# A change to a kernel

A Trainium2 kernel in raw Bass. Each change is traced through the code before it is run; then its result is given, and at the end why.

## The inputs

From the reference program:

~~~python
D_MODEL = 2048
BATCH = 1
SEQ = 128
DEPTH = 2
DEC_BATCH = 1
DEC_SEQ = 128
PAST_LEN = 128
GRID_W = 64
HEAD_DIM = 64
BLK = 128
A_HEADS = 8
A_KV_HEADS = 2
A_GROUP = A_HEADS // A_KV_HEADS
WIN = 128
DIFF_HEADS = 4
DIFF_V_DIM = 2 * HEAD_DIM
NA_HEADS = 8
NA_ROWS = 8
NA_COLS = 16
F_GROUPS = 4
F_GROUP_W = 128
N_BRANCH = 4
BR_W = A_HEADS * HEAD_DIM
IN_W = A_HEADS * HEAD_DIM + 2 * A_KV_HEADS * HEAD_DIM + 2 * DIFF_HEADS * 2 * HEAD_DIM + DIFF_HEADS * DIFF_V_DIM + 3 * NA_HEADS * HEAD_DIM + F_GROUPS * F_GROUP_W
N_GROUPS = 4
EXP_PER_GROUP = 4
N_EXPERTS = N_GROUPS * EXP_PER_GROUP
TOP_K = 2
D_EXPERT = 256
ROPE_BASE = 10000.0
EPS = 1e-6
NEG = -1e30
kernel_name = 'hybrid_diffusion_prefix_trunk_step'
F32 = jnp.float32
_drawn_inputs = setup_inputs
def setup_inputs(seed: int = 0) -> dict:
    key = jax.random.key(seed)
    ks = iter(jax.random.split(key, 40))
    def nrm(shape, scale=1.0):
        return jax.random.normal(next(ks), shape, F32) * scale
    D = D_MODEL
    return {
        'x_prompt': nrm((BATCH, SEQ, D)),
        'x_sample': nrm((DEC_BATCH, DEC_SEQ, D)),
        'cache_attn_k': nrm((DEC_BATCH, DEPTH, PAST_LEN, A_KV_HEADS, HEAD_DIM)),
        'cache_attn_v': nrm((DEC_BATCH, DEPTH, PAST_LEN, A_KV_HEADS, HEAD_DIM)),
        'cache_diff_k': nrm((DEC_BATCH, DEPTH, PAST_LEN, DIFF_HEADS, 2, HEAD_DIM)),
        'cache_diff_v': nrm((DEC_BATCH, DEPTH, PAST_LEN, DIFF_HEADS, DIFF_V_DIM)),
        'cache_na_k': nrm((DEC_BATCH, DEPTH, PAST_LEN, NA_HEADS, HEAD_DIM)),
        'cache_na_v': nrm((DEC_BATCH, DEPTH, PAST_LEN, NA_HEADS, HEAD_DIM)),
        'c': nrm((DEC_BATCH, D)),
        'c_ctx': nrm((D,)),
        'w_mod': nrm((DEPTH, D, 6 * D), D ** -0.5),
        'b_mod': nrm((DEPTH, 6 * D), 0.01),
        'norm1_g': 1.0 + nrm((DEPTH, D), 0.05),
        'w_in': nrm((DEPTH, D, IN_W), D ** -0.5),
        'attn_sink': nrm((DEPTH, A_HEADS)),
        'diff_lambda': nrm((DEPTH, 4, HEAD_DIM), 0.1),
        'diff_sub_g': 1.0 + nrm((DEPTH, DIFF_V_DIM), 0.05),
        'na_rpb': nrm((DEPTH, NA_HEADS, 2 * NA_ROWS - 1, 2 * NA_COLS - 1), 0.1),
        'w_branch': nrm((DEPTH, N_BRANCH, BR_W, D), BR_W ** -0.5),
        'w_gate': nrm((DEPTH, D, N_BRANCH * D), D ** -0.5),
        'b_gate': nrm((DEPTH, N_BRANCH * D), 0.01),
        'w_out': nrm((DEPTH, D, D), D ** -0.5),
        'norm2_g': 1.0 + nrm((DEPTH, D), 0.05),
        'w_router_group': nrm((DEPTH, D, N_GROUPS), D ** -0.5),
        'b_router_group': nrm((DEPTH, N_GROUPS), 0.01),
        'w_router_expert': nrm((DEPTH, D, N_EXPERTS), D ** -0.5),
        'b_router_expert': nrm((DEPTH, N_EXPERTS), 0.01),
        'w_exp_gate': nrm((DEPTH, N_EXPERTS, D, D_EXPERT), D ** -0.5),
        'w_exp_up': nrm((DEPTH, N_EXPERTS, D, D_EXPERT), D ** -0.5),
        'w_exp_down': nrm((DEPTH, N_EXPERTS, D_EXPERT, D), D_EXPERT ** -0.5),
        'final_g': 1.0 + nrm((D,), 0.05),
    }
def setup_inputs(seed=0):
    import zlib
    import numpy as np
    out = dict(_drawn_inputs(seed))
    spreads = {}
    factors = {'b_gate': 3.48,
     'b_router_group': 3.093,
     'attn_sink': 8.0,
     'na_rpb': 2.879,
     'b_router_expert': 3.01}
    for name, (base, spread) in spreads.items():
        noise = np.random.default_rng([zlib.crc32(name.encode()), seed]).standard_normal(out[name].shape)
        drawn = base * np.exp(spread * noise) if base else spread * noise
        out[name] = __import__('jax').numpy.asarray(drawn.astype(out[name].dtype))
    for name, factor in factors.items():
        out[name] = (out[name] * factor).astype(out[name].dtype)
    return out
~~~

## The kernel

This version passes the check below. Parts that the changes do not touch are left out, as marked.

~~~python
import math
from contextlib import ExitStack
import numpy as np
import concourse.bass as bass
from concourse import mybir
F32 = mybir.dt.float32
F32R = mybir.dt.float32r
U32 = mybir.dt.uint32
I32 = mybir.dt.int32
ALU = mybir.AluOpType
ACT = mybir.ActivationFunctionType
AX = mybir.AxisListType
P = 128
TILES = 2
PROMPT, SAMPLE = 0, 1
COLS = 512
KB = 4
RAW_SLOTS = 4
SPLIT_SLOTS = 2
MOD_SLOTS = 4
HALF = 2
HALVES = KB // HALF
HD = 64
EPS = 1e-6
GRID_W = 64
NA_ROWS, NA_COLS = 8, 16
PAD_W = 128
def need(engine, semaphore, count):
    if not (isinstance(count, int) and count <= 0):
        engine.wait_ge(semaphore, count)
class Cursor:
    def __init__(self):
        self.at = {}
        self.loop = None
        self.first = False
    def next(self, name):
        k = self.at.get(name, 0)
        self.at[name] = k + 1
        if self.loop is None:
            return k
        register, first, start, rates = self.loop
        return (register - first) * rates.get(name, 0) + k
    def done(self, name):
        k = self.next(name)
        self.at[name] -= 1
        return k
    def parity(self, name, slots):
        return self.at.get(name, 0) % slots
    def rounds(self, engine, count, body, left_out=None):
        start = dict(self.at)
        self.first = True
        body(0)
        self.first = False
# ... lines 54 to 68 left out
def shape_constants():
# ... lines 70 to 76 left out
    fourier = np.concatenate([np.cos(w), np.sin(w)], 1).astype(np.float32)
    ident = np.eye(P, dtype=np.float32)
    back = t // GRID_W * GRID_W + GRID_W - 1 - t % GRID_W
# ... lines 80 to 90 left out
    which = np.tile(np.arange(16, dtype=np.float32), (P, 1))
# ... lines 92 to 97 left out
    places, at = {}, 0
# ... lines 99 to 102 left out
def trunk(nc, io, places, sizes):
    D = io["x_prompt"].shape[2]
    DEPTH = io["attn_sink"].shape[0]
    NK = D // P
    NE, DE, IN_W = sizes
    NCH = D // COLS
    MODS = 6 * D // COLS
# ... lines 110 to 122 stand in the diff
    AQ, AK, AV, BQ, BK, BV, CQ, CK, CV, FF = 0, 512, 640, 768, 1280, 1792, 2304, 2816, 3328, 3840
    IN_CHUNKS = IN_W // COLS
    IN_REST = IN_W - IN_CHUNKS * COLS
    GROUP_N = 4
    PER = NE // GROUP_N
# ... lines 128 to 133 left out
    with ExitStack() as ctx:
        spot = [(nc.sbuf_base + 31) // 32 * 32]
        def place(name, shape, dtype=F32, at=None):
            size = 4 * int(np.prod(shape[1:]))
            where = spot[0] if at is None else at
            t = nc.alloc_sbuf_tensor_at(name, shape, dtype, offset=where)
            if at is None:
                spot[0] += (size + 31) // 32 * 32
            return t
# ... lines 143 to 152 left out
        win_low = place("win_low", [P, NK, P], F32R, at=spot[0] - 8192)
        region = spot[0]
        br_high = place("br_high", [P, NK, TILES, P], F32R)
        br_low = place("br_low", [P, NK, TILES, P], F32R)
# ... lines 157 to 163 stand in the diff
        gate_row = place("gate_row", [P, TILES, D], at=mix)
        mixer_row = place("mixer_row", [P, TILES, D], at=region + 40960)
        merged_t_high = place("merged_t_high", [P, KB, TILES, P], F32R, at=region + 57344)
        merged_t_low = place("merged_t_low", [P, KB, TILES, P], F32R, at=region + 61440)
# ... lines 168 to 172 left out
        ones_at = spot[0] - 8192
        sig = place("sig", [P, TILES, COLS], at=spot[0] - 8192)
        prod = place("prod", [P, TILES, COLS], at=spot[0] - 4096)
        p_t = place("p_t", [P, 8, P])
# ... lines 177 to 182 stand in the diff
        lam_in = place("lam_in", [P, 4, HD], at=spot[0] - 2048)
        cache_a = place("cache_a", [P, 2, 128], at=spot[0] - 1024)
        mod_sums = place("mod_sums", [P, COLS])
        const = place("const", [P, places["order"][0] + 2])
        pick = place("pick", [36, 4, P], F32R)
        mod = place("mod", [P, 2, MODS * 4, 2])
        gains = place("gains", [P, 2 * DEPTH, NK])
        scale_t = place("scale_t", [P, NK, TILES])
        cond = place("cond", [P, NK, 32])
        sub_g = place("sub_g", [P, DEPTH])
        sinks = place("sinks", [P, DEPTH, A_H])
        small = place("small", [P, 128])
        spans = place("spans", [P, 2, NE], I32, at=spot[0] - 256)
# ... lines 196 to 211 left out
        sum_sq, rstd = small[:, 0:2], small[:, 2:4]
        lam_sum, lam_exp, lam = small[:, 4:6], small[:, 6:8], small[:, 8:9]
        top = small[:, 16:24]
        neg_top = small[:, 24:32]
# ... lines 216 to 227 stand in the diff
        back_banks = (turn_banks, (banks[4], mod_bank))
        def sem(name):
            return ctx.enter_context(nc.semaphore(name))
        raw_in = [sem(f"raw_in{i}") for i in range(RAW_SLOTS)]
        high_ready, unit_used = sem("high_ready"), sem("unit_used")
# ... lines 233 to 238 stand in the diff
        pick_in, pick_ready, vectors_in = sem("pick_in"), sem("pick_ready"), sem("vectors_in")
        bg_in, bg_clear, bg_high, bg_ready = sem("bg_in"), sem("bg_clear"), sem("bg_high"), sem("bg_ready")
        squares, mean_ready, root_ready, normed_ready = sem("squares"), sem("mean_ready"), sem("root_ready"), sem("normed_ready")
        norm_turned, norm_full, norm_high, norm_low = sem("norm_turned"), sem("norm_full"), sem("norm_high"), sem("norm_low")
        roped = sem("roped")
        cache_a_in, cache_bc_in, hankel_in, lam_in_s, router_in = sem("cache_a_in"), sem("cache_bc_in"), sem("hankel_in"), sem("lam_in_s"), sem("router_in")
        lam_sum_ready, lam_exp_ready = sem("lam_sum_ready"), sem("lam_exp_ready")
        hankel_ready = sem("hankel_ready")
        f_first, f_copied, f_second = sem("f_first"), sem("f_copied"), sem("f_second")
        qk_turned, qk_ready = sem("qk_turned"), sem("qk_ready")
        scored, top_ready, exp_ready, weights_ready = sem("scored"), sem("top_ready"), sem("exp_ready"), sem("weights_ready")
        p_turned, p_ready, pv_done, out_high, out_low = sem("p_turned"), sem("p_ready"), sem("pv_done"), sem("out_high"), sem("out_low")
        sub_squares, sub_mean, sub_root, sub_ready, sub_turned = sem("sub_squares"), sem("sub_mean"), sem("sub_root"), sem("sub_ready"), sem("sub_turned")
        row_summed, row_ready = sem("row_summed"), sem("row_ready")
        merged_turned, merged_high, merged_low = sem("merged_turned"), sem("merged_high"), sem("merged_low")
        routed, route_top, route_exp, comb_ready = sem("routed"), sem("route_top"), sem("route_exp"), sem("comb_ready")
        gate_diag_ready, mixer_diag_ready = sem("gate_diag_ready"), sem("mixer_diag_ready")
        final_in, final_scaled, out_stored, cache_stored = sem("final_in"), sem("final_scaled"), sem("out_stored"), sem("cache_stored")
        x_ready = sem("x_ready")
        numbers_in, keys_ready, keys_spread, sort_ready = sem("numbers_in"), sem("keys_ready"), sem("keys_spread"), sem("sort_ready")
# ... lines 259 to 278 left out
        GROUPS = [(j, b, t, g) for j, (b, t) in enumerate(jobs()) for g in range(2)]
        NG = len(GROUPS)
# ... lines 281 to 289 left out
        def unit(name, i):
            return io[name][bass.ds(i, 1)].rearrange("a p (k n) -> p (a k) n", k=KB)
        block = ctx.enter_context(nc.Block())
        @block.sync
        def _(sp):
            at = Cursor()
            def load(src, width=COLS):
                slot = at.parity("unit", RAW_SLOTS)
                at.next("unit")
                need(sp, low_ready[slot], at.next(f"in{slot}") * HALVES)
                sp.dma_start(raw_w[:, slot, :, 0:width], src).then_inc(raw_in[slot], 16)
            def load_mod(l, c):
                for j in range(UPC):
# ... lines 303 to 308 stand in the diff
                    load_mod(l, c)
            sp.dma_start(const[:, :], io["const"]).then_inc(start_in, 16)
# ... lines 311 to 331 left out
            for l in range(DEPTH):
# ... lines 333 to 347 left out
                                         src).then_inc(hankel_in, 16)
                def w_in_pair(i):
# ... lines 350 to 357 stand in the diff
                def mixers():
                    beside = mod_stage(l, "fourier") + mod_stage(l, "attention")
                    load_mods(beside[:1])
                    sp.wait_ge(chunk_read, LAYER_CHUNKS * l + IN_CHUNKS + 1)
                    for name, a, n in (("new_attn_k", AK, 128), ("new_attn_v", AV, 128), ("new_diff_k", BK, 512),
                                       ("new_diff_v", BV, 512), ("new_na_k", CK, 512), ("new_na_v", CV, 512)):
# ... lines 364 to 370 stand in the diff
                    sp.dma_start(cache_bc[:, 1, :], io["cache_na_v"][0, l].rearrange("s h d -> s (h d)")).then_inc(cache_bc_in, 16)
                    load_mods(beside[early:])
                def gates(n):
# ... lines 374 to 379 stand in the diff
                                mixers()
                                sp.wait_ge(bg_clear, l + 1)
                            need(sp, bg_ready, r)
                            for row in (0, 32):
# ... lines 384 to 399 stand in the diff
                def routing():
                    sp.dma_start(numbers[:, :], io["numbers"]).then_inc(numbers_in, 16)
                    load_mods(mod_stage(l, "norm") + mod_stage(l, "turn back"))
                def experts(i):
                    for h in range(2):
                        for j in range(UPC):
                            slot = at.parity("unit", RAW_SLOTS)
                            at.next("unit")
                            need(sp, low_ready[slot], at.next(f"in{slot}") * HALVES)
                            sp.dma_start(raw_w[:, slot, :, :], unit("w_exp_gate_up", (i * 2 + h + l * NE) * UPC + j)).then_inc(raw_in[slot], 16)
# ... lines 410 to 424 left out
        def _(act):
            at = Cursor()
            def split_high(width=COLS):
                slot, part = at.parity("unit", RAW_SLOTS), at.parity("unit", SPLIT_SLOTS)
# ... lines 429 to 431 left out
                for h in range(HALVES):
                    need(act, unit_used, (u - SPLIT_SLOTS) * HALVES + h + 1)
                    ks = slice(h * HALF, (h + 1) * HALF)
                    act.activation(high_w[:, part, ks, 0:width], raw_w[:, slot, ks, 0:width], ACT.Copy).then_inc(high_ready, 1)
            def split_early(half):
                if half == 0:
                    act.wait_ge(raw_in[at.parity("unit", RAW_SLOTS)], at.done(f"in{at.parity('unit', RAW_SLOTS)}") * 16 + 16)
                slot, part, u = at.parity("unit", RAW_SLOTS), at.parity("unit", SPLIT_SLOTS), at.done("unit")
                act.wait_ge(unit_used, (u - SPLIT_SLOTS) * HALVES + half + 1)
                ks = slice(half * HALF, (half + 1) * HALF)
# ... lines 442 to 454 left out
            def norm():
# ... lines 456 to 466 left out
            for l in range(DEPTH):
# ... lines 468 to 675 left out
                def window_piece(j, first):
                    at.next("window")
                    if first is not None:
                        act.wait_ge(unit_used, (at.done("unit") - UPC + 1) * HALVES)
                        ks = slice(j * KB, (j + 1) * KB)
# ... lines 681 to 716 left out
                def sorted_out(pair, after):
                    n = at.next("sorted_out")
                    act.wait_ge(unit_used, (at.done("unit") - after) * HALVES)
# ... lines 720 to 736 left out
            act.wait_ge(added, NCH * DEPTH)
            root_mean_square()
# ... lines 739 to 745 stand in the diff
                    dve.wait_ge(high_ready, u * HALVES + h + 1)
# ... lines 747 to 752 stand in the diff
                ks = slice(half * HALF, (half + 1) * HALF)
                dve.tensor_tensor(low_w[:, part, ks, :], raw_w[:, slot, ks, :], high_w[:, part, ks, :].bitcast(F32),
                                  ALU.subtract).then_inc(low_ready[slot], 1)
                if half == HALVES - 1:
                    at.next("unit")
            def mod_copy():
                m = at.next("mod_copy")
                dve.wait_ge(mod_used, m * UPC + UPC)
                need(dve, mod_turned, m)
                dve.tensor_copy(mod_sums[:, :], mod_bank[:, :]).then_inc(mod_copied, 1)
            def mod_store(layer, c):
                m = at.next("mod_store")
                dve.wait_ge(mod_turned, m + 1)
# ... lines 766 to 776 stand in the diff
                dve.tensor_scalar(sum_sq, sum_sq, 1.0 / D, EPS, ALU.mult, ALU.add)
                dve.drain()
                dve.reciprocal(rstd, sum_sq).then_inc(mean_ready, 1)
                dve.wait_ge(root_ready, n + 1)
            def norm(l, which, mod_units=0):
# ... lines 782 to 793 left out
                def scaled(t):
                    dve.tensor_scalar(normed[:, t, :], x[:, t, :], rstd[:, t:t + 1], None, ALU.mult).then_inc(normed_ready, 1)
# ... lines 796 to 821 left out
            dve.tensor_tensor(cond[:, :, 0:2].rearrange("p k w -> p w k"),
                              mod_bank[:, 0:2 * NK].rearrange("p (w k) -> p w k", w=2),
                              sig[:, 0, 0:2 * NK].rearrange("p (w k) -> p w k", w=2), ALU.mult).then_inc(cond_ready, 1)
# ... lines 825 to 829 left out
            at.at["mod_unit"] = UPC * FIRST
            dve.wait_ge(vectors_in, 16 * 4 * DEPTH)
            for l in range(DEPTH):
                dve.tensor_scalar(sub_g[:, l:l + 1], sub_g[:, l:l + 1], 1.0 - LAM[l], None, ALU.mult)
# ... lines 834 to 841 stand in the diff
                for j in range(UPC):
                    split_low(IN_REST)
# ... lines 844 to 846 left out
                for a, n in ((AQ, 10), (BQ, 16)):
                    pair = proj[:, SAMPLE, a:a + n * HD].rearrange("p (h x y f) -> p h x y f", x=2, y=2, f=HD // 4)
                    one, two = pair[:, :, :, 0, :], pair[:, :, :, 1, :]
# ... lines 850 to 859 left out
                    dve.tensor_tensor(two, two, u, ALU.add).then_inc(roped, 1)
# ... lines 861 to 865 left out
                dve.tensor_reduce(lam_sum, quad[:, :, 0, :], AX.X, ALU.add).then_inc(lam_sum_ready, 1)
                dve.wait_ge(hankel_in, 64 * (l + 1))
                dve.tensor_tensor(hankel[:, :, :], hankel[:, :, :], mask.unsqueeze(1).broadcast_to([P, C_H, P]), ALU.add).then_inc(hankel_ready, 1)
                def out_rest(first, step, t, source, scale=None):
                    n = at.next("out")
                    dve.wait_ge(out_high, n + 1)
                    s = slice(first, first + step * (source.shape[1] - 1) + 1, step)
                    if scale is None:
                        done = dve.tensor_tensor(br_low[:, s, t, :], source, br_high[:, s, t, :].bitcast(F32), ALU.subtract)
                    else:
# ... lines 876 to 886 stand in the diff
                dve.drain()
                dve.tensor_scalar(lam, lam, LAM[l], None, ALU.add)
                def tops(G):
                    j, b, t, g = GROUPS[G]
                    w, k = P * keys(t), 4 * (G % 2)
                    dve.wait_ge(scored, NG * l + G + 1)
                    for h in range(2):
                        bank, _ = score_row(G, h, t)
# ... lines 895 to 902 left out
                    dve.tensor_scalar(neg_top[:, k:k + 4], top[:, k:k + 4], -1.0, None, ALU.mult).then_inc(top_ready, 1)
                def weights(G):
# ... lines 905 to 923 left out
                    else:
                        done = dve.tensor_tensor(e, e, rsum[:, k:k + 4].unsqueeze(2).broadcast_to([P, 4, w]), ALU.mult)
                    done.then_inc(weights_ready, 1)
                tops(0)
                for G, (j, b, t, g) in enumerate(GROUPS):
# ... lines 929 to 935 stand in the diff
                    elif g == 1:
# ... lines 937 to 942 left out
                        dve.tensor_tensor(e_buf[:, G % 2, 0:512].rearrange("p (h n) -> p h n", n=P),
                                          banks[4][:, :].rearrange("p (h n) -> p h n", n=P),
                                          sub_rstd.unsqueeze(2).broadcast_to([P, B_H, P]), ALU.mult).then_inc(sub_ready, 1)
                        out_rest(4, 1, t, banks[4][:, :].rearrange("p (k n) -> p k n", n=P), scale=sub_g[:, l:l + 1])
                    mod_step(0)
                def merge(pair, b, n, after):
# ... lines 949 to 953 left out
                    dve.wait_ge(unit_used, (at.done("unit") - after) * HALVES)
# ... lines 955 to 965 left out
                def add_to_x(m, after):
# ... lines 967 to 969 left out
                    dve.wait_ge(unit_used, (at.done("unit") - after) * HALVES)
# ... lines 971 to 974 left out
                    dve.tensor_tensor(x[:, :, cols], x[:, :, cols], prod[:, :, :], ALU.add).then_inc(chunk_read, 1)
                def merged_rest():
                    for t in range(TILES):
# ... lines 978 to 989 stand in the diff
                                dve.wait_ge(bg_high, r + 1)
                                dve.tensor_tensor(bg_split[32:36, :], bg_raw[32:36, :], bg_split[32:36, :].bitcast(F32), ALU.subtract).then_inc(bg_ready, 1)
                            if j == 1 and later and (b != 2 or at.first):
# ... lines 993 to 999 stand in the diff
                            merge(proj_pair(1), 1, n, 2)
                            dve.wait_ge(row_ready, 2 * ROWS * l + ROWS)
                            split_low()
# ... lines 1003 to 1011 left out
                split_low()
                add_to_x(0, 2)
                split_low()
# ... lines 1015 to 1020 stand in the diff
                norm(l, 1, len(mod_stage(l, "norm")) * UPC // (2 * KB))
# ... lines 1022 to 1036 left out
                dve.tensor_scalar(route[:, :, 41:42], picked[:, :, 0:1], -1.0, None, ALU.mult).then_inc(route_top, 1)
# ... lines 1038 to 1040 left out
                    dve.tensor_scalar(groups_of[:, t, 0:4], constant("which")[:, 0:4], route[:, t, 40:41], None, ALU.is_equal)
                    done = dve.tensor_scalar(groups_of[:, t, 4:9], constant("which")[:, 0:5], route[:, t, 40:41], None, ALU.is_gt)
# ... lines 1043 to 1058 left out
                count, one_window, first = ranks[:, 96:100], ranks[:, 100:104], ranks[:, 104:108]
# ... lines 1060 to 1094 left out
                    dve.tensor_scalar(comb[:, t, :], constant("which"), route[:, t, 44:45], route[:, t, 46:47], ALU.is_equal, ALU.mult)
                    dve.tensor_scalar(route[:, t, 48:64], constant("which"), route[:, t, 45:46], route[:, t, 47:48], ALU.is_equal, ALU.mult)
# ... lines 1097 to 1130 left out
                def window_piece(j, first):
                    n = at.next("window")
                    if first is not None:
                        dve.wait_ge(window_high, n + 1)
                        ks = slice(j * KB, (j + 1) * KB)
# ... lines 1136 to 1205 left out
        def _(pe):
            at = Cursor()
            def chunk(highs, lows, first_block, blocks, width=COLS, bias=None):
                pair = at.parity("chunk", 2)
                need(pe, chunk_read, at.next("chunk") - 1)
                for j in range(blocks // KB):
                    part, slot = at.parity("unit", SPLIT_SLOTS), at.parity("unit", RAW_SLOTS)
# ... lines 1213 to 1229 left out
            def mod_units(units):
                for _ in range(units):
                    slot, j = at.parity("mod_unit", MOD_SLOTS), at.parity("mod_unit", UPC)
                    at.next("mod_unit")
                    if j == 0:
                        need(pe, mod_stored, at.next("mod_chunk"))
                    pe.wait_ge(mod_in[slot], at.next(f"mod_in{slot}") * 16 + 16)
                    for k in range(KB):
                        done = pe.matmul(mod_bank[32 * k:32 * k + 32, :], cond[:, j * KB + k, :], mod_w[:, slot, k, :],
                                         start=j == 0, stop=j == UPC - 1)
                    done.then_inc(mod_used, 1)
            def mod_turn():
                pe.wait_ge(mod_copied, at.next("mod_turn") + 1)
                for k in range(4):
# ... lines 1244 to 1252 stand in the diff
                t, g = i // KB, i % KB
                for k in range(g * KB, (g + 1) * KB):
                    done = pe.matmul(banks[4][:, t * 32:t * 32 + 20], by_token_t[:, k, t, :], router_raw[:, k, :], start=k == 0, stop=k == NK - 1)
                return done
            def norm(mods=0, routes=False):
                for i in range(2 * KB):
                    t, g = i // KB, i % KB
                    n = at.next("norm_group")
                    if g == 0:
                        pe.wait_ge(normed_ready, at.next("norm") + 1)
# ... lines 1263 to 1278 left out
            turn(mod_bank, 224, normed[0:4 * NK, 0, 3 * P:4 * P], 4 * NK).then_inc(start_turned, 1)
# ... lines 1280 to 1285 left out
            for l in range(DEPTH):
                norm()
                pe.wait_ge(norm_low, 2 * KB * (l + 1))
                def w_in_pair(i):
                    for h in range(2):
# ... lines 1291 to 1296 stand in the diff
                    need(pe, f_copied, n)
                    for g in range(4):
# ... lines 1299 to 1301 left out
                    mod_step(UPC)
                    pe.wait_ge(f_copied, n + 1)
                    need(pe, out_low, at.next("out"))
# ... lines 1305 to 1312 stand in the diff
                    if b == "A":
                        srcs = [row[:, AQ + i * P:AQ + (i + 1) * P] for i in range(5)]
# ... lines 1315 to 1335 left out
                def scores(G):
# ... lines 1337 to 1340 left out
                    for r, (q, k, half, head) in enumerate(heads(b, g)):
                        rows = slice(half * HD, (half + 1) * HD)
                        bank, c = score_row(G, r, t)
# ... lines 1344 to 1365 left out
                def values(G):
# ... lines 1367 to 1374 left out
                    for r in ((0, 2) if b == "B" else range(4)):
                        head = rows[r][3]
                        a, width = value_cols(b, head)
                        vals = [v[:, a:a + width] for v in ((old, new) if t == SAMPLE else (new,))]
                        for i, v in enumerate(vals):
# ... lines 1380 to 1382 left out
                            else:
                                half, slot = head % 2, (head // 4 if b == "A" else r // 2)
                                done = pe.matmul(banks[4][half * HD:(half + 1) * HD, slot * P:(slot + 1) * P], v, p_t[:, n, :], **ends)
                            n += 1
                    done.then_inc(pv_done, 1)
                    if b == "B" and g == 1:
                        pe.wait_ge(sub_ready, at.next("sub") + 1)
                        for h in range(B_H):
# ... lines 1391 to 1404 stand in the diff
                        turn_qk(j + 1)
                pe.wait_ge(out_low, at.done("out"))
# ... lines 1407 to 1411 left out
                def mixer_row_product(i):
                    pe.wait_ge(mixer_diag_ready, ROWS * l + i + 1)
                    need(pe, row_ready, 2 * ROWS * l + i - 1)
                    pe.matmul(turn_banks[i % 2][:, :], ones[:, :], diag[:, i % 2, :], start=True, stop=True).then_inc(row_summed, 1)
# ... lines 1416 to 1422 left out
                def w_out():
                    pe.wait_ge(merged_low, at.done("merged"))
# ... lines 1425 to 1438 left out
                at.rounds(pe, NCH, gates, {n: k for n, k in W_OUT_SLOTS.items() if n[:2] != "in"} | {"chunk": NCH, "merged": TILES})
# ... lines 1440 to 1445 stand in the diff
                mod_step(0)
# ... lines 1447 to 1503 left out
                def of_windows(count, body):
                    start = dict(at.at)
                    def own(*windows):
# ... lines 1507 to 1520 left out
                def expert_chunk(turned_bank, piece, row, windows):
                    pair = at.parity("chunk", 2)
                    need(pe, chunk_read, at.next("chunk") - 1)
                    for j in range(UPC):
# ... lines 1525 to 1532 left out
                        part, slot = at.parity("unit", SPLIT_SLOTS), at.parity("unit", RAW_SLOTS)
# ... lines 1534 to 1550 left out
                def experts(g):
                    for h in range(PER):
                        count = pe.value_load(spans[0:1, 1, bass.ds(g * PER + h, 1)], min_val=0, max_val=2 * P)
# ... lines 1554 to 1567 left out
                def down_units(pair, g, windows):
                    for unit in (2 * g, 2 * g + 1):
                        part, slot = at.parity("unit", SPLIT_SLOTS), at.parity("unit", RAW_SLOTS)
# ... lines 1571 to 1593 left out
                def back(out, g, sorted_chunks):
# ... lines 1595 to 1607 left out
                back(back_banks[1], GROUP_N - 1, at.done("chunk"))
        @block.gpsimd
# ... lines 1610 to 1616 stand in the diff
                    need(pool, row_summed, 2 * ROWS * l + i - 1 if i > 1 else 0)
                    for k in range(KB):
# ... lines 1619 to 1622 left out
                pool.wait_ge(mod_stored, MOD_ORDER.index((l, MODS - 1)) + 1)
# ... lines 1624 to 1630 left out
def kernel(**inputs):
# ... lines 1632 to 1640 left out
    def units(name, w):
# ... lines 1642 to 1669 left out
~~~

## The check

Each version is built for the chip and then run in the instruction-level simulator with its race detector on. The run must end, and the outputs must be finite and agree with the reference within bounds. A version can fail by a data race, a semaphore race, a deadlock, NaN or inf, wrong values, a read of memory that it has not written, or a refusal by the build. The simulator fills memory that was never written with NaN and refuses most reads of bytes that still belong to an earlier tile.

## Change 1, to the kernel above

~~~diff
--- before.py
+++ after.py
@@ -110,13 +110,14 @@
     UPC = NK // KB
     FIRST = 2 * D // COLS
     def mod_stage(l, stage):
-        spans = {"fourier": [(l, FIRST, FIRST + 2)], "attention": [(l, FIRST + 2, MODS - 2)]}
+        spans = {"fourier": [(l, 2 * FIRST, 2 * FIRST + 2)], "attention": [(l, 2 * FIRST + 2, MODS)]}
         if l + 1 < DEPTH:
-            spans = {"fourier": [(l, FIRST, FIRST + 4)], "attention": [(l, FIRST + 4, MODS)],
-                     "norm": [(l + 1, 0, FIRST - 4)], "turn back": [(l + 1, FIRST - 4, FIRST)]}
-        else:
-            spans |= {"norm": [(l, MODS - 2, MODS)]}
+            spans = {"fourier": [(l, 2 * FIRST, 2 * FIRST + 3)], "attention": [(l, 2 * FIRST + 3, MODS), (l + 1, 0, 4)],
+                     "norm": [(l + 1, 4, FIRST)]}
         return [(m, c) for m, a, b in spans.get(stage, []) for c in range(a, b)]
+    DENSE = FIRST // 2
+    IN_MODS, GATE_MODS = FIRST, FIRST + DENSE
+    DENSE_IN, DENSE_LAYER = DENSE * UPC, 3 * DENSE * UPC
     STAGES = ("fourier", "attention", "norm", "turn back")
     MOD_ORDER = [(0, c) for c in range(FIRST)] + [m for l in range(DEPTH) for s in STAGES for m in mod_stage(l, s)]
     A_H, B_H, C_H = 8, 4, 8
@@ -157,7 +158,10 @@
         proj = place("proj", [P, TILES, IN_W])
         mix = spot[0]
         final_gain = place("final_gain", [P, D], at=mix)
-        merged = place("merged", [P, TILES, COLS], at=mix)
+        in_mod_w = place("in_mod_w", [P, 2, KB, COLS], at=region)
+        in_mod_acc = place("in_mod_acc", [P, DENSE, 2, COLS], at=region + 16384)
+        gate_mod_w = place("gate_mod_w", [P, 2, HALF, COLS], at=region + 32768)
+        gate_mod_acc = place("gate_mod_acc", [P, DENSE, 2, COLS], at=mix)
         spot[0] += 4 * TILES * D
         hid_high = place("hid_high", [P, NE * 2, TILES, P], F32R, at=region)
         hid_low = place("hid_low", [P, NE * 2, TILES, P], F32R, at=region + 4 * NE * 2 * TILES * P)
@@ -177,6 +181,7 @@
         full_at = spot[0] - 4096
         full = place("full", [P, 2, COLS], at=full_at)
         cache_bc = place("cache_bc", [P, 2, 512])
+        merged = place("merged", [P, TILES, COLS], at=spot[0] - 4096)
         unsort = place("unsort", [P, GROUP_N, TILES, P], F32R, at=spot[0] - 4096)
         bg_split = place("bg_split", [36, COLS], F32R, at=spot[0] - 4096)
         bg_raw = place("bg_raw", [36, COLS])
@@ -216,12 +221,14 @@
         esum = small[:, 32:40]
         rsum = small[:, 40:48]
         esink = small[:, 48:56]
+        unit_cond = small[:, 96:104].rearrange("p (k w) -> p k w", w=2)
         sub_sq, sub_rstd = small[:, 56:60], small[:, 60:64]
         def constant(name):
             a, n = places[name]
             return const[:, a:a + n]
         ident, mirror, mask = constant("ident"), constant("mirror"), constant("mask")
         fourier = constant("fourier")
+        one = constant("which")[:, 1:2]
         fold = const[:, places["fold"][0]:places["fold"][0] + 2]
         banks = [ctx.enter_context(nc.psum_tensor(f"bank{i}", [P, 512], F32)) for i in range(8)]
         turn_banks, mod_bank = banks[5:7], banks[7]
@@ -233,6 +240,8 @@
         low_ready = [sem(f"low_ready{i}") for i in range(RAW_SLOTS)]
         chunk_read, gate_ready = sem("chunk_read"), sem("gate_ready")
         mod_in = [sem(f"mod_in{i}") for i in range(MOD_SLOTS)]
+        dense_in = [sem(f"dense_in{i}") for i in range(2)]
+        dense_used, dense_summed, dense_stored = sem("dense_used"), sem("dense_summed"), sem("dense_stored")
         mod_used, mod_copied, mod_turned, mod_stored = sem("mod_used"), sem("mod_copied"), sem("mod_turned"), sem("mod_stored")
         hid_turned, hid_high_ready, hid_stored = sem("hid_turned"), sem("hid_high_ready"), sem("hid_stored")
         start_in, start_turned, cond_sig, cond_ready = sem("start_in"), sem("start_turned"), sem("cond_sig"), sem("cond_ready")
@@ -303,6 +312,10 @@
                     slot = at.parity("mod_unit", MOD_SLOTS)
                     need(sp, mod_used, at.next("mod_unit") - MOD_SLOTS + 1)
                     sp.dma_start(mod_w[:, slot, :, :], unit("w_mod", (c + l * MODS) * UPC + j)).then_inc(mod_in[slot], 16)
+            def load_dense(tile, c, j, ks):
+                slot = at.parity("dense", 2)
+                need(sp, dense_used, at.next("dense") - 1)
+                sp.dma_start(tile[:, slot, :, :], unit("w_mod", c * UPC + j)[:, ks, :]).then_inc(dense_in[slot], 16)
             def load_mods(chunks):
                 need(sp, unit_used, (at.done("unit") - UPC) * HALVES if chunks else 0)
                 for l, c in chunks:
@@ -350,8 +363,14 @@
                     for h in range(2):
                         for j in range(UPC):
                             load(unit("w_in", (i * 2 + h + l * IN_CHUNKS) * UPC + j))
+                            if j % 2 and not (h == 0 and at.first):
+                                mod_unit(2 * h + j // 2, i)
                         if h == 0 and at.first:
                             operands()
+                            mod_unit(0, i)
+                            mod_unit(1, i)
+                def mod_unit(d, i):
+                    load_dense(in_mod_w, l * MODS + IN_MODS + d, i, slice(0, KB))
                 at.rounds(sp, IN_CHUNKS // 2, w_in_pair)
                 for j in range(UPC):
                     load(unit("w_in_rest", l * UPC + j), IN_REST)
@@ -364,7 +383,7 @@
                         dst = io[name][0, l]
                         dst = dst.rearrange("s h m d -> s (h m d)") if name == "new_diff_k" else dst.rearrange("s h d -> s (h d)")
                         sp.dma_start(dst, proj[:, PROMPT, a:a + n]).then_inc(cache_stored, 16)
-                    early = len(mod_stage(l, "fourier")) + 7
+                    early = len(mod_stage(l, "fourier")) + 1 + len(mod_stage(l, "attention")) // 2
                     load_mods(beside[1:early])
                     sp.wait_ge(pv_done, NG * l + 6)
                     sp.dma_start(cache_bc[:, 0, :], io["cache_na_k"][0, l].rearrange("s h d -> s (h d)")).then_inc(cache_bc_in, 16)
@@ -374,6 +393,8 @@
                     for b in range(4):
                         for j in range(UPC):
                             load(unit("w_gate", (n + (l * 4 + b) * NCH) * UPC + j))
+                            if j % 2 == 0 and (b or not at.first):
+                                mod_half(b, n, j // 2)
                         if b == 0:
                             r = at.next("bg")
                             if at.first:
@@ -384,16 +405,23 @@
                                 sp.dma_start(bg_raw[row:row + 4, :],
                                              io["b_gate"][l].rearrange("(b n) -> b n", b=4)[:, bass.ds(n * COLS, COLS)]
                                              ).then_inc(bg_in, 16)
+                            if at.first:
+                                sp.wait_ge(pv_done, NG * (l + 1))
+                                sp.wait_ge(cache_stored, 16 * 6 * (l + 1))
+                                for h in range(2):
+                                    mod_half(b, n, h)
                         load(unit("w_branch", n + (l * 4 + b) * NCH))
                         if b == 1 and not at.first:
                             w_out(n - 1)
+                def mod_half(d, n, h):
+                    load_dense(gate_mod_w, l * MODS + GATE_MODS + d, n, slice(h * HALF, (h + 1) * HALF))
                 def w_out(quarter):
                     for m in range(NCH):
                         load(unit("w_out", (m + l * NCH) * UPC + quarter))
                 at.rounds(sp, NCH, gates, W_OUT_SLOTS)
                 w_out(NCH - 1)
                 def merge():
-                    sp.wait_ge(cache_stored, 16 * 6 * (l + 1))
+                    sp.wait_ge(dense_used, DENSE_LAYER * (l + 1))
                     sp.dma_start(router_raw[:, :, 0:4], io["w_router_group"][l].rearrange("(k p) n -> p k n", p=P)).then_inc(router_in, 16)
                     sp.dma_start(router_raw[:, :, 4:20], io["w_router_expert"][l].rearrange("(k p) n -> p k n", p=P)).then_inc(router_in, 16)
                 merge()
@@ -739,7 +767,7 @@
         @block.vector
         def _(dve):
             at = Cursor()
-            def split_low(width=COLS):
+            def split_low(width=COLS, beside=None):
                 slot, part = at.parity("unit", RAW_SLOTS), at.parity("unit", SPLIT_SLOTS)
                 u = at.next("unit")
                 for h in range(HALVES):
@@ -747,6 +775,27 @@
                     ks = slice(h * HALF, (h + 1) * HALF)
                     dve.tensor_tensor(low_w[:, part, ks, 0:width], raw_w[:, slot, ks, 0:width],
                                       high_w[:, part, ks, 0:width].bitcast(F32), ALU.subtract).then_inc(low_ready[slot], 1)
+                    if beside is not None:
+                        beside(h)
+            def unit_rows(i):
+                dve.drain()
+                dve.tensor_copy(unit_cond, cond[:, bass.ds(i * KB, KB), 0:2])
+            def dense_wait():
+                slot = at.parity("dense", 2)
+                at.next("dense")
+                dve.wait_ge(dense_in[slot], at.next(f"dense_in{slot}") * 16 + 16)
+                return slot
+            def dense_product(acc, weights, k, w):
+                if w == 0:
+                    dve.drain()
+                row = unit_cond[:, k, w:w + 1]
+                if at.first and k == 0:
+                    return dve.tensor_scalar(acc, weights, row, None, ALU.mult)
+                return dve.scalar_tensor_tensor(acc, weights, row, acc, ALU.mult, ALU.add)
+            def dense_store(layer, c, bank):
+                dve.wait_ge(dense_summed, at.next("dense_store") + 1)
+                own = mod[:, layer, 4 * c:4 * (c + DENSE), :]
+                dve.tensor_tensor(own, own, bank[:, 0:8 * DENSE].rearrange("p (k w) -> p k w", w=2), ALU.add).then_inc(dense_stored, 1)
             def split_early(half):
                 slot, part, u = at.parity("unit", RAW_SLOTS), at.parity("unit", SPLIT_SLOTS), at.done("unit")
                 dve.wait_ge(high_ready, u * HALVES + half + 1)
@@ -766,11 +815,13 @@
                 own = mod[:, layer, bass.ds(c * 4, 4), :]
                 dve.tensor_tensor(own, own, mod_bank[:, 0:8].rearrange("p (k w) -> p k w", w=2), ALU.add).then_inc(mod_stored, 1)
             def mod_step(units):
-                if at.done("mod_store") < at.done("mod_copy"):
-                    mod_store(*MOD_ORDER[at.done("mod_store")])
-                at.at["mod_unit"] = at.done("mod_unit") + units
-                if at.done("mod_unit") // UPC > at.done("mod_copy"):
-                    mod_copy()
+                for unit in range(max(units, 1)):
+                    if at.done("mod_store") < at.done("mod_copy"):
+                        mod_store(*MOD_ORDER[at.done("mod_store")])
+                    if units:
+                        at.at["mod_unit"] = at.done("mod_unit") + 1
+                    if at.done("mod_unit") // UPC > at.done("mod_copy"):
+                        mod_copy()
             def root_mean_square():
                 n = at.next("norm")
                 dve.wait_ge(squares, 2 * n + 2)
@@ -834,8 +885,18 @@
             for l in range(DEPTH):
                 norm(l, 0)
                 def w_in_pair(i):
-                    for j in range(2 * UPC):
-                        split_low()
+                    unit_rows(i)
+                    for d in range(DENSE):
+                        slot = at.parity("dense", 2)
+                        def products(k):
+                            if k == 0:
+                                dense_wait()
+                            for w in range(2):
+                                done = dense_product(in_mod_acc[:, d, w, :], in_mod_w[:, slot, k, :], k, w)
+                            if k == KB - 1:
+                                done.then_inc(dense_used, 1)
+                        split_low(beside=products)
+                        split_low(beside=lambda h: products(HALVES + h))
                     at.next("chunk")
                     at.next("chunk")
                 at.rounds(dve, IN_CHUNKS // 2, w_in_pair)
@@ -876,11 +937,11 @@
                         done = dve.scalar_tensor_tensor(br_low[:, s, t, :], source, scale, br_high[:, s, t, :].bitcast(F32),
                                                         ALU.mult, ALU.subtract)
                     done.then_inc(out_low, 1)
+                dense_store(l, IN_MODS, turn_banks[0])
                 for t in (SAMPLE, PROMPT):
                     mod_step(UPC)
                     out_rest(4 * BRANCH["F"], 1, t, banks[4][:, :].rearrange("p (g n) -> p g n", n=P))
-                    if len(mod_stage(l, "fourier")) > TILES:
-                        mod_step(UPC)
+                    mod_step(UPC * len(mod_stage(l, "fourier")) // TILES - UPC)
                 mod_step(0)
                 dve.wait_ge(lam_exp_ready, l + 1)
                 dve.tensor_tensor(lam, lam_exp[:, 0:1], lam_exp[:, 1:2], ALU.subtract)
@@ -929,7 +990,7 @@
                     weights(G)
                     if G + 1 < NG:
                         tops(G + 1)
-                    mod_step(UPC)
+                    mod_step(UPC * len(mod_stage(l, "attention")) // NG)
                     if b != "B":
                         first, step = (g, 2) if b == "A" else (8 + 2 * g, 1)
                         out_rest(first, step, t, banks[4][:, 0:2 * P].rearrange("p (k n) -> p k n", n=P))
@@ -978,12 +1039,25 @@
                         dve.wait_ge(merged_high, at.next("merged") + 1)
                         dve.tensor_tensor(merged_t_low[:, :, t, :], turn_banks[t][:, :].rearrange("p (k n) -> p k n", n=P),
                                           merged_t_high[:, :, t, :].bitcast(F32), ALU.subtract).then_inc(merged_low, 1)
+                def half_products(d, j):
+                    if j == 0:
+                        return None
+                    slot = (j - 1) // 2
+                    def product(h):
+                        k, w = (j - 1) % 2, h
+                        if k == 0 and w == 0:
+                            assert dense_wait() == slot
+                        done = dense_product(gate_mod_acc[:, d, w, :], gate_mod_w[:, slot, k, :], slot * HALF + k, w)
+                        if k and w:
+                            done.then_inc(dense_used, 1)
+                    return product
                 def gates(n):
                     r = at.next("bg")
+                    unit_rows(n)
                     for b in range(4):
                         later = b or not at.first
                         for j in range(UPC):
-                            split_low()
+                            split_low(beside=half_products(b, j))
                             if b == 2 and j < 2 and not at.first:
                                 add_to_x(NCH - 2 + j, 2)
                             if b == 0 and j == 1:
@@ -993,7 +1067,7 @@
                                 merge(proj_pair((b + 3) % 4), (b + 3) % 4, n if b else n - 1, 2)
                             if b == 1 and j == UPC - 1 and not at.first:
                                 merged_rest()
-                        split_low()
+                        split_low(beside=half_products(b, UPC))
                         if b == 1 and not at.first:
                             split_low()
                             split_low()
@@ -1015,6 +1089,7 @@
                 add_to_x(1, 2)
                 add_to_x(2, 1)
                 add_to_x(3, 0)
+                dense_store(l, GATE_MODS, mod_bank)
                 at.at["row"] = 2 * ROWS * l + 2 * ROWS
                 dve.wait_ge(router_in, 32 * (l + 1))
                 dve.memset(route[:, :, 0:8], -3e38)
@@ -1244,9 +1319,19 @@
                     done = pe.matmul(mod_bank[:, 2 * k:2 * k + 2], mod_sums[:, k * P:(k + 1) * P], fold, start=True, stop=True)
                 done.then_inc(mod_turned, 1)
             def mod_step(units):
-                if at.done("mod_unit") // UPC > at.done("mod_turn"):
-                    mod_turn()
-                mod_units(units)
+                for unit in range(max(units, 1)):
+                    if at.done("mod_unit") // UPC > at.done("mod_turn"):
+                        mod_turn()
+                    if units:
+                        mod_units(1)
+            def dense_sums(bank, acc, count):
+                pe.wait_ge(dense_used, count)
+                for d in range(DENSE):
+                    for k in range(4):
+                        for w in range(2):
+                            i = (d * 4 + k) * 2 + w
+                            done = pe.matmul(bank[:, i:i + 1], acc[:, d, w, k * P:(k + 1) * P], one, start=True, stop=True)
+                done.then_inc(dense_summed, 1)
             def turn(bank, col, src, width=P):
                 return pe.transpose(bank[:, col:col + width], src, ident[0:src.shape[0], 0:src.shape[0]])
             def route_logits(i):
@@ -1291,6 +1376,7 @@
                         chunk(in_high, in_low, 0, NK)
                 at.rounds(pe, IN_CHUNKS // 2, w_in_pair)
                 chunk(in_high, in_low, 0, NK, IN_REST)
+                dense_sums(turn_banks[0], in_mod_acc, DENSE_LAYER * l + DENSE_IN)
                 pe.wait_ge(chunk_read, LAYER_CHUNKS * l + IN_CHUNKS + 1)
                 for t in (SAMPLE, PROMPT):
                     n = at.next("fourier")
@@ -1305,8 +1391,7 @@
                     half = e_buf[:, t, :].rearrange("p (g c n) -> p g c n", g=4, c=2)
                     pe.matmul(banks[4][:, :], fourier[:, 0:P], half[:, :, 0, :], start=True, stop=False)
                     pe.matmul(banks[4][:, :], fourier[:, P:2 * P], half[:, :, 1, :], start=False, stop=True).then_inc(f_second, 1)
-                    if len(mod_stage(l, "fourier")) > TILES:
-                        mod_step(UPC)
+                    mod_step(UPC * len(mod_stage(l, "fourier")) // TILES - UPC)
                 def turn_qk(j):
                     b, t = jobs()[j]
                     row = proj[:, t, :]
@@ -1391,14 +1476,16 @@
                             done = turn(banks[4], h * P, e_buf[:, G % 2, h * P:(h + 1) * P])
                         done.then_inc(sub_turned, 1)
                 mod_step(0)
+                pe.wait_ge(dense_stored, 2 * l + 1)
                 turn_qk(0)
                 scores(0)
                 for G, (j, b, t, g) in enumerate(GROUPS):
                     if G + 1 < NG:
                         scores(G + 1)
-                    mod_step(2)
+                    units = UPC * len(mod_stage(l, "attention")) // NG
+                    mod_step(units // 2)
                     turn_weights(G)
-                    mod_units(UPC - 2)
+                    mod_step(units - units // 2)
                     values(G)
                     mod_step(0)
                     if g == 0 and j + 1 < len(jobs()):
@@ -1440,6 +1527,8 @@
                 pe.wait_ge(chunk_read, at.done("chunk"))
                 turn_merged()
                 w_out()
+                dense_sums(mod_bank, gate_mod_acc, DENSE_LAYER * (l + 1))
+                pe.wait_ge(dense_stored, 2 * l + 2)
                 at.at["row"] = 2 * ROWS * l + ROWS
                 pe.wait_ge(router_in, 32 * (l + 1))
                 norm(len(mod_stage(l, "norm")) * UPC // (2 * KB), routes=True)
@@ -1610,7 +1699,7 @@
         def _(pool):
             for l in range(DEPTH):
                 pool.wait_ge(pv_done, NG * (l + 1))
-                pool.wait_ge(mod_stored, MOD_ORDER.index((l, FIRST + 3)) + 1)
+                pool.wait_ge(dense_stored, 2 * l + 1)
                 pool.memset(ones[:, :], 1.0)
                 for i in range(ROWS):
                     t, g = i // KB, i % KB
~~~

### Trace

1. Hunks in order.
 - `mod_stage` is re-split. With D=2048: NK=16, UPC=4, FIRST=8, MODS=24, DENSE=4, IN_MODS=8, GATE_MODS=12, DENSE_IN=16, DENSE_LAYER=48.
 - Tiles: `in_mod_w`, `in_mod_acc` at `region`; `gate_mod_w` at region+32768; `gate_mod_acc` at `mix`; `merged` moves from `mix` to `spot[0] - 4096` after `cache_bc`.
 - `unit_cond` = small[:, 96:104]; `one` = constant("which")[:, 1:2].
 - Semaphores `dense_in[2]`, `dense_used`, `dense_summed`, `dense_stored`.
 - SP: `load_dense`, `mod_unit`, `mod_half`, `early`, and new waits in gates and `merge`.
 - DVE: `split_low(beside=)`, `dense_product`, `dense_store`, a looping `mod_step`.
 - PE: looping `mod_step`, `dense_sums`, waits on `dense_stored`.
 - Pool: waits `dense_stored` 2l+1.

2. Chunk lists. Layer 0: fourier 16..18 (3), attention 19..23 plus (1,0..3) (9), norm (1,4..7) (4). Layer 1: fourier 16,17 and attention 18..23. Chunks 8..11 and 12..15 go to the dense path. Together that is 24 per layer, each once. Fourier units per tile: 4 + (12//2 - 4) = 6, twice gives 12; layer 1 gives 4 + 0. Attention, if NG is 12: 36//12=3 and 24//12=2. The counts close.

3. Can the looping `mod_step` hang? Layer 0, G=1: PE starts at 3 units, runs unit 4, then `turn_weights(1)`, then `mod_step(2)`, whose first trip waits `mod_copied`. DVE has done `weights(1)` and `tops(2)` (scores issued), copies at unit 4, and on its next trip waits `mod_turned`, which PE gives. PE unit 5 then waits `mod_stored`, which DVE gives. G=3 ends at 12 units: PE turns in the `mod_step(0)` after values, and DVE stores in its own `mod_step(0)`. G=11 ends at 36, flushed the same way. Layer 1 crosses at odd G in that same `mod_step(0)`. No cycle.

4. SP `early`: layer 0 is 3+1+4=8 chunks, 32 units. PE needs 12+18=30 up to `values(5)`, so `pv_done` 6 is reachable. The last early load needs 28 units used, which also lies within G=5. Layer 1: 6 chunks, 24 units, against 8+12=20. Closed.

5. Dense counts. `w_in_pair`: four rounds of four loads = 16; DVE waits once per d and increments `dense_used` at k=3, so 16. Gates: per b, j=1,2 use slot 0 and j=3,4 use slot 1, `dense_used` at k=1,w=1, so 8 per round and 32 in all; 48 per layer. Parity is even at every round start. The first SP trip puts mod_unit(0),(1) after `operands()`, then 2 and 3: same order as DVE reads them.

6. Arithmetic. `unit_cond` is copied after a drain, and every w==0 product drains first. The w=1 accumulator's previous write is also before that drain. First write is `tensor_scalar` at k=0 of the first round. `dense_sums` puts column (d*4+k)*2+w, and `dense_store` reads "p (k w)" over 32 columns: they agree. `which` column 1 is 1.0 from np.arange(16). Both matmul operands are F32 in SBUF, the output one PSUM column.

7. Space. br_high is 16*2*128*4=16384 bytes and br_low the same, so `in_mod_w` (16384) and `in_mod_acc` (16384) fit them exactly, and proj starts at region+32768. `gate_mod_w` is 8192 bytes, ending at region+40960 where `mixer_row` starts. Its first load follows `sp.wait_ge(pv_done, NG * (l + 1))` and the `cache_stored` wait, so proj is finished. `gate_mod_acc` is 16384 bytes at mix, the size reserved there. `spans` covers small columns 64..95, so 96..103 are clear of it; the left-out lines around 196 could hold other aliases. Whether layer 1's first `in_mod_w` load follows the last read of `hid_high` depends on the left-out `operands()`.

8. `merged` at its new address. `cache_bc` is 2*512*4=4096 bytes, so `spot[0] - 4096` is its start, call it C. `merged` is 2*512*4=4096 bytes: C..C+4095 on 128 partitions. The next lines put `unsort` at C and `bg_split = place("bg_split", [36, COLS], F32R, at=spot[0] - 4096)` also at C, since `at=` does not move `spot[0]`. So `bg_split` is partitions 0..35 of `merged[:, 0, :]`, byte for byte. Are both live together?

9. Round 0 of gates, DVE. At b=0, j=1 it waits `bg_high` and writes the low part into `bg_split[32:36, :]`, giving `bg_ready`. At b=1, j=1 the branch `if j == 1 and later` calls `merge(proj_pair(0), 0, 0, 2)`, and b=2, b=3 call it for 1 and 2. The bias load is made only at b=0 (`r = at.next("bg")`), for all four branches: "(b n) -> b n", rows 0..3 and 32..35, selected through `pick`. So `bg_split` has to survive until the b=3 gate chunk, while the branch sums are gathered in `merged` from b=1. The merge body is left out, but the sum over four branches needs this tile, later turned for `merged_t_high`. Rows 0..3 and 32..35 of tile 0's sum therefore replace the gate biases of later branches.

10. The other direction. The sum of round 0 is live through b=0 of round 1, where `merge(..., 3, n - 1, 2)` adds the last branch. Before that merge, DVE waits `bg_high` and writes `bg_split[32:36, :]` for round 1. Partitions 0..35 of tile 0 lose three branches of their sum, and 0..3 and 32..35 hold bias parts instead. This is destructive on every schedule.

11. Race or only wrong values? In `chunk` the printed lines go from `need(pe, chunk_read, ...)` directly to `for j in range(blocks // KB)`, so the bias matmul is not before the loop. If it sits at the last unit or after, PE reads `bg_split` for b=1 after `low_ready` of unit 3. DVE gives that after merge(0) at j=1, so the pair is ordered. The next merge waits `unit_used` for (done - 2) units, which reaches the branch unit after that chunk, so it follows the bias read. The round 1 bias high write is on ACT, whose splits wait `unit_used` counts depending on later `low_ready`, hence after merge(2). DVE's merge(3) follows its wait on `bg_high`. The old ordering chains thus seem to cover the alias. A bias matmul at unit 0 or 1 would instead be unordered with the merge write; those lines are left out.

12. Size and kind of the error. The true bias is about 0.035 (0.01*3.48). The substituted values are gated branch sums of order one, fed to the gates of all 256 tokens, and 36 token rows lose most of their sum. Everything is finite, since both tiles are written before they are read.

13. `dense_sums(mod_bank, ...)` waits `dense_used` 48(l+1), after all attention stores, and PE then waits `dense_stored` 2l+2 before the norm. `turn_banks[0]` is held until `dense_stored` 2l+1 before `turn_qk(0)`. Pool's gate chunks 8..11 are covered by 2l+1. These hold.

14. Ranking: the `merged`/`bg_split` alias is certain on every schedule and shows as finite wrong outputs. A race on the same bytes, or on `hid_high` in layer 1, is possible only through unseen lines. The forecast is wrong values.

Verdict before the run: it gives wrong values (chance of passing: 6 in 100).

### Result

The version read memory that it had not written, or went out of bounds.

~~~text
RuntimeError: Attempt to read data for sbuf tensor bg_split_86 (id: 43) accessed memory that's potentially conflicting with
  - merged_84 (line 140, 
~~~

## Trying a fix

Steps 8 to 10 found it: the refused read of `bg_split_86` meets bytes taken by `merged_84` (the message is cut there). The biases need 2048 bytes outside `cache_bc`; `mod_sums` offers them between attention and the second norm, once its last `mod_turn` is awaited.

~~~diff
--- before.py
+++ after.py
@@ -184,9 +184,9 @@
         merged = place("merged", [P, TILES, COLS], at=spot[0] - 4096)
         unsort = place("unsort", [P, GROUP_N, TILES, P], F32R, at=spot[0] - 4096)
-        bg_split = place("bg_split", [36, COLS], F32R, at=spot[0] - 4096)
         bg_raw = place("bg_raw", [36, COLS])
         lam_in = place("lam_in", [P, 4, HD], at=spot[0] - 2048)
         cache_a = place("cache_a", [P, 2, 128], at=spot[0] - 1024)
         mod_sums = place("mod_sums", [P, COLS])
+        bg_split = place("bg_split", [36, COLS], F32R, at=spot[0] - 2048)
         const = place("const", [P, places["order"][0] + 2])
         pick = place("pick", [36, 4, P], F32R)
@@ -401,4 +401,5 @@
                                 mixers()
                                 sp.wait_ge(bg_clear, l + 1)
+                                sp.wait_ge(mod_stored, MOD_ORDER.index(mod_stage(l, "attention")[-1]) + 1)
                             need(sp, bg_ready, r)
                             for row in (0, 32):
~~~

The tiles no longer overlap and no space is added. The `mod_stored` wait puts the bias load, and so likely the first write of `bg_split`, after the last `mod_turn`; all units it needs are loaded by then. The next `mod_copy` follows the gate chunks through `mod_used`. A left-out clear of `bg_split` before the bias load could race, and the layer 1 load of `in_mod_w` over `hid_high` remains unproved. A pass is somewhat more likely than not. Chance of passing: 60 in 100.

The patched version passed the check.

The run confirms that the refused read is gone; `merged` and `bg_split` no longer share bytes. It does not show the patched version on a chip. The move cures the fault and undoes no part of the change. The added `mod_stored` wait guards a first write of `bg_split` in left-out lines, which is a guess. It may be more order than needed.

## Why change 1 failed

The rule comes from the check's text: most reads of bytes that still belong to an earlier tile are refused. In the passing kernel `merged` stood at `mix`, so different addresses protected the pair, and no semaphore had to. A chip would be harmed: the code puts `bg_split` on bytes of `merged`, so branch sums replace biases (not run). The body of `merge` and the bias matmul are left out, so which write and which read met is inferred; the overlap itself is printed, and the message names both tiles.

The trace in hindsight. Step 12 went wrong: "Everything is finite, since both tiles are written before they are read." It tested only for NaN from unwritten memory and assumed that a read of overwritten bytes goes through and yields numbers. The check says that the simulator "refuses most reads of bytes that still belong to an earlier tile", so the run stops at a refused read, before any output is compared. Step 14 carried the error into "finite wrong outputs", which describes what a chip would likely give, not what this checker reports.

Step 12's "order one" for the substituted values was an estimate, not run. The recounted sizes and unit totals in steps 2, 4, 5 and 7 stand. The race left possible in steps 11 and 14 was not reported. The patched version keeps `in_mod_w` at `region` and passed, with no race on `hid_high` reported; the lines that order that load are left out.

To carry over. When a tile is moved by a hand-set offset, list every other tile whose bytes overlap its new range, at whatever offset it starts, and compare lifetimes through the loop. If two named tiles overlap while live, expect this simulator to refuse most reads of the overwritten one before wrong values are compared.
